# A change to a kernel

A Trainium2 kernel in Tile for eight cores. Each change is traced through the code before it is run; then its result is given, and at the end why.

## The inputs

From the reference program:

~~~python
D_MODEL = 1024
BATCH = 1
SEQ = 1024
DEPTH = 1
MIX_WIDTH = D_MODEL
ATT_WIDTH = MIX_WIDTH // 2
GMLP_WIDTH = MIX_WIDTH - ATT_WIDTH
ATT_HEAD_DIM = 64
N_ATT_HEADS = ATT_WIDTH // ATT_HEAD_DIM
N_GMLP_GROUPS = 8
GMLP_GROUP_DIM = GMLP_WIDTH // N_GMLP_GROUPS
CHUNK = 128
Q_BLOCK = 128
D_FF = 2816
CONV_WIDTH = 3
EPS = 1e-6
Q_END = ATT_WIDTH
K_END = 2 * ATT_WIDTH
V_END = 3 * ATT_WIDTH
U_END = V_END + GMLP_WIDTH
G_END = U_END + GMLP_WIDTH
IN_COLS = G_END + N_ATT_HEADS
kernel_name = "fox_gmlp_convffn_hybrid"
_drawn_inputs = setup_float32
def setup_float32(seed: int = 0) -> dict:
    key = jax.random.key(0)
    ks = jax.random.split(key, 16)
    f32 = jnp.float32
    x = jax.random.normal(ks[0], (BATCH, SEQ, D_MODEL), f32)
    norm_mix_g = 1.0 + 0.02 * jax.random.normal(ks[1], (DEPTH, D_MODEL), f32)
    w_in = jax.random.normal(ks[2], (DEPTH, D_MODEL, IN_COLS), f32) * D_MODEL ** -0.5
    b_forget = 2.0 + 0.5 * jax.random.normal(ks[3], (DEPTH, N_ATT_HEADS), f32)
    gmlp_norm_g = 1.0 + 0.02 * jax.random.normal(ks[4], (DEPTH, GMLP_WIDTH), f32)
    w_spatial = jax.random.normal(ks[5], (DEPTH, N_GMLP_GROUPS, CHUNK, CHUNK), f32) * CHUNK ** -0.5
    b_spatial = 1.0 + 0.1 * jax.random.normal(ks[6], (DEPTH, N_GMLP_GROUPS, CHUNK), f32)
    w_out = jax.random.normal(ks[7], (DEPTH, MIX_WIDTH, D_MODEL), f32) * MIX_WIDTH ** -0.5
    norm_ffn_g = 1.0 + 0.02 * jax.random.normal(ks[8], (DEPTH, D_MODEL), f32)
    w_up = jax.random.normal(ks[9], (DEPTH, D_MODEL, 2 * D_FF), f32) * D_MODEL ** -0.5
    conv_w = jax.random.normal(ks[10], (DEPTH, CONV_WIDTH, 2 * D_FF), f32) * CONV_WIDTH ** -0.5
    conv_b = 0.01 * jax.random.normal(ks[11], (DEPTH, 2 * D_FF), f32)
    w_down = jax.random.normal(ks[12], (DEPTH, D_FF, D_MODEL), f32) * D_FF ** -0.5
    norm_final_g = 1.0 + 0.02 * jax.random.normal(ks[13], (D_MODEL,), f32)
    return {"x": x, "norm_mix_g": norm_mix_g, "w_in": w_in, "b_forget": b_forget,
            "gmlp_norm_g": gmlp_norm_g, "w_spatial": w_spatial, "b_spatial": b_spatial,
            "w_out": w_out, "norm_ffn_g": norm_ffn_g, "w_up": w_up, "conv_w": conv_w,
            "conv_b": conv_b, "w_down": w_down, "norm_final_g": norm_final_g}
def setup_float32(seed=0):
    import zlib
    import numpy as np
    out = dict(_drawn_inputs(seed))
    spreads = {}
    factors = {'norm_mix_g': 3.543,
     'gmlp_norm_g': 8.0,
     'norm_ffn_g': 4.552,
     'conv_b': 22.153,
     'norm_final_g': 7.537}
    for name, (base, spread) in spreads.items():
        noise = np.random.default_rng([zlib.crc32(name.encode()), seed]).standard_normal(out[name].shape)
        drawn = base * np.exp(spread * noise) if base else spread * noise
        out[name] = __import__('jax').numpy.asarray(drawn.astype(out[name].dtype))
    for name, factor in factors.items():
        out[name] = (out[name] * factor).astype(out[name].dtype)
    return out
def setup_inputs():
    return {k: jnp.asarray(v).astype(jnp.bfloat16) for k, v in setup_float32(0).items()}
~~~

## The kernel

This version passes the check below. Lines that stand in the diff are not repeated here, as marked.

~~~python
import concourse.bass as bass
from concourse import mybir
from concourse.kernels.custom_comms.mesh import tile_mesh_allgather_device, tile_mesh_alltoall_device
AF = mybir.ActivationFunctionType
ALU = mybir.AluOpType
AX = mybir.AxisListType
BF = mybir.dt.bfloat16
F32 = mybir.dt.float32
G8 = [list(range(8))]
EPS = 1e-6
NEG = -1.0e30
def input_shard_spec():
    eight = ("core_a", "core_b", "hbm")
    return {
        "w_spatial": (None, eight, None, None),
        "b_spatial": (None, eight, None),
        "gmlp_norm_g": (None, eight),
        "b_forget": (None, eight),
    }
def kernel(tc, ins, outs):
    nc = tc.nc
    out = outs[0][0]
    x = ins["x"][0]
    w_in = ins["w_in"][0]
# ... lines 25 to 95 stand in the diff
                                  in_=ins["conv_w"][0][:, bass.ds(pid * 352 + a * 2816, 352)])
                nc.sync.dma_start(out=cw[3:4, a * 352:(a + 1) * 352],
                                  in_=ins["conv_b"][0:1, bass.ds(pid * 352 + a * 2816, 352)])
        def load_w_out():
            for r in range(0, 8, 4):
                for a in range(2):
                    w_o = w_out[a * 512 + r * 64:a * 512 + r * 64 + 256, :].rearrange("(r p) n -> p r n", p=64)
                    nc.sync.dma_start(out=w_out_sb[a * 64:(a + 1) * 64, r:r + 4], in_=w_o)
        def load_w_up():
            w_up_v = w_up.rearrange("(t p) c -> p t c", p=128)
            for a in range(2):
                nc.sync.dma_start(out=w_up_sb[:, :, a * 352:(a + 1) * 352],
# ... lines 108 to 113 stand in the diff
        def hold(i, ap):
            nc.sync.dma_start(out=gate[:, i:i + 1], in_=ap)
        par = sb.tile([128, 17], F32, name="par")
        bc65 = sb.tile([128, 65], F32, name="bc65")
        wsT = sb.tile([128, 128], BF, name="wsT")
        def params0():
            p0 = ps()
            nc.tensor.matmul(p0[:, 0:17], lhsT=rows[:], rhs=ident[0:17, 0:17], start=True, stop=True)
            nc.vector.tensor_copy(par[:], p0[:, 0:17])
        def params1():
            p1 = ps()
            nc.tensor.matmul(p1[:, 0:65], lhsT=onesb[:], rhs=prow[:, 0:65], start=True, stop=True)
            nc.vector.tensor_copy(bc65[:], p1[:, 0:65])
# ... lines 127 to 142 stand in the diff
        hs0 = [sb.tile([128, 512], BF, name=f"hs0_{h}") for h in range(2)]
        hs = [sb.tile([128, 512], BF, name=f"hsend{h}") for h in range(2)]
        xT = [sb.tile([128, 8, 512], BF, name=f"xT{h}", tag=f"xT{h}") for h in range(2)]
        hr = [sb.tile([128, 8, 512], BF, name=f"hrecv{h}") for h in range(2)]
        orecv = [None, None]
        hc = sb.tile([128, 6, 2 + 1024], BF, name="hc")
        acts = [sb.tile([128, 3, 512], BF, name=f"acts{h}") for h in range(2)]
        actr = [sb.tile([128, 8, 3, 64], BF, name=f"actr{h}") for h in range(2)]
        osend = [sb.tile([128, 512], BF, name=f"os{h}") for h in range(2)]
# ... lines 152 to 171 stand in the diff
        def sumsq(src):
            junk = wk.tile([128, 512], BF, name="junk2", tag="junk2")
            s1 = wk.tile([128, 1], F32, name="s1", tag="s1")
            nc.scalar.activation(junk[:], src, AF.Square, accum_out=s1[:])
            return s1
        def row_rstd(s1):
            p = ps()
            nc.tensor.matmul(p[:, 0:1], lhsT=pairs[:], rhs=s1[:], start=True, stop=True)
            s3 = wk.tile([128, 1], F32, name="s3", tag="s3")
            rsqrt_mean(s3[:], p[:, 0:1], 1024.0)
            return s3
        def norm_transpose(src, s3, gain, dst):
            hn = wk.tile([128, 512], BF, name="hn", tag="hn")
            nc.vector.tensor_scalar(hn[:], src, s3[:], None, ALU.mult)
            tp = ps(BF, (128, 4, 2, 64))
            for d in range(4):
                nc.tensor.transpose(tp[:, d], hn[:, d * 128:(d + 1) * 128], ident[:])
            nc.vector.tensor_tensor(dst.rearrange("p (c d f) -> p d c f", c=2, d=4), tp[:],
                                    gain.rearrange("p (c d) -> p d c", c=2).unsqueeze(3).to_broadcast(
# ... lines 191 to 196 stand in the diff
            tile_mesh_allgather_device(tc, xT[h][:].rearrange("p k (r f) -> p k r f", r=8),
                                       hs0[h][:].rearrange("p (k f) -> p k f", k=8), "R p k f -> S p k R f",
                                       replica_groups=G8)
        def warm(n, src):
            p = ps()
# ... lines 202 to 217 stand in the diff
                nc.vector.tensor_copy(vaug[:, T:T + 2, 0:64], pns[h, tt][:, :, 128:192])
# ... lines 219 to 230 stand in the diff
            nc.scalar.mul(qa[0:64, cols], pq[0:64, :], 0.125)
            nc.vector.tensor_copy(ka[0:64, cols], pq[64:128, :])
        def forget1(h):
            t4 = slice(4 * h, 4 * h + 4)
            ab = wk.tile([128, 4], F32, name="ab", tag="ab")
            ex = wk.tile([128, 4], F32, name="ex", tag="ex")
            ln = wk.tile([128, 4], F32, name="ln", tag="ln")
            mn = wk.tile([128, 4], F32, name="mn", tag="mn")
            nc.vector.tensor_scalar(mn[:], z[:, t4], 0.0, None, ALU.min)
            nc.vector.scalar_tensor_tensor(ab[:], mn[:], 2.0, z[:, t4], ALU.mult, ALU.subtract)
            nc.scalar.activation(ex[:], ab[:], AF.Exp)
            nc.scalar.activation(ln[:], ex[:], AF.Ln, bias=1.0)
            pns[h, "f"] = (ln, mn)
        def forget2(h):
            t4 = slice(4 * h, 4 * h + 4)
            ln, mn = pns[h, "f"]
            nc.vector.tensor_tensor(nlf[:, t4], ln[:], mn[:], ALU.subtract)
            nc.vector.tensor_tensor_scan(pref[:, 4 * h + 1:4 * h + 5], onesf[:, 0:4], nlf[:, t4],
                                         pref[:, 4 * h:4 * h + 1], ALU.mult, ALU.add)
            pc = ps()
# ... lines 251 to 264 stand in the diff
            sq = wk.tile([128, 4, 64], F32, name="sq", tag="sq")
            nc.vector.tensor_tensor(sq[:], uv[:, t4, 64:128], uv[:, t4, 64:128], ALU.mult)
            sg_ss = wk.tile([128, 4], F32, name="sg_ss", tag="sg_ss")
            nc.vector.reduce_sum(sg_ss[:], sq[:], axis=AX.X)
            rs = wk.tile([128, 4], F32, name="sg_rs", tag="sg_rs")
            rsqrt_mean(rs[:], sg_ss[:], 64.0)
            pns[h, "rs"] = rs
            vg = wk.tile([128, 4, 64], F32, name="vg", tag="vg")
            nc.vector.tensor_tensor(vg[:], uv[:, t4, 64:128], bc65[:, 0:64].unsqueeze(1).to_broadcast([128, 4, 64]),
                                    ALU.mult)
            pns[h, "vg"] = vg
        def gmlp1b(h):
            vns[h] = wk.tile([128, 4, 64], BF, name="vn", tag="vn")
            nc.vector.tensor_tensor(vns[h][:], pns[h, "vg"][:],
                                    pns[h, "rs"][:].unsqueeze(2).to_broadcast([128, 4, 64]), ALU.mult)
        def gmlp2(h):
# ... lines 281 to 345 stand in the diff
        s1s, s3s = [None, None], [None, None]
        def stage3a(h):
            p = ps()
            for r in range(8):
                for c in range(2):
                    nc.tensor.matmul(p[c * 64:(c + 1) * 64, :], lhsT=mixr[h][:, r, :],
                                     rhs=w_out_sb[:, r, c * 512:(c + 1) * 512], start=(r == 0), stop=(r == 7))
            nc.vector.tensor_tensor(h2[h][:], p[:], xr[h][:], ALU.add)
            s1s[h] = sumsq(h2[h][:])
        def stage3b(h):
            s3s[h] = row_rstd(s1s[h])
        def stage3c(h):
            norm_transpose(h2[h][:], s3s[h], par[:, 8:16], hs[h][:])
            gather(hr[h][:], hs[h][:])
        def conv_params():
            pw = ps()
            for ct in range(6):
                n = 96 if ct % 3 == 2 else 128
                c0 = (ct // 3) * 352 + (ct % 3) * 128
                nc.tensor.matmul(pw[0:n, ct * 4:ct * 4 + 4], lhsT=cw[:, c0:c0 + n], rhs=ident[0:4, 0:4], start=True,
                                 stop=True)
            for a in range(2):
                nc.vector.tensor_copy(cwT[:, a * 3:a * 3 + 2, :].rearrange("p a b -> p (a b)"),
                                      pw[:, a * 12:a * 12 + 8])
                nc.vector.tensor_copy(cwT[0:96, a * 3 + 2, :], pw[0:96, a * 12 + 8:a * 12 + 12])
            pg = ps()
            for c in range(2):
                nc.tensor.matmul(pg[c * 64:(c + 1) * 64, :], lhsT=onesb[:, 0:64],
                                 rhs=prow[:, 65 + c * 512:65 + (c + 1) * 512], start=True, stop=True)
            nc.scalar.copy(gfin[:], pg[:])
        ys = {}
        def up(h, ft, a):
            b = 2 + h * 512
            n = 96 if ft == 2 else 128
            ct = a * 3 + ft
            c0 = a * 352 + ft * 128
            p = ps()
            for kt in range(8):
                nc.tensor.matmul(p[0:n, :], lhsT=w_up_sb[:, kt, c0:c0 + n], rhs=hr[h][:, :, kt * 64:(kt + 1) * 64],
                                 start=(kt == 0), stop=(kt == 7))
            nc.scalar.copy(hc[0:n, ct, b:b + 512], p[0:n, :])
            y0 = wk.tile([128, 512], BF, name="y0", tag="y0")
            y1 = wk.tile([128, 512], BF, name="y1", tag="y1")
            y2 = wk.tile([128, 512], BF, name="y2", tag="y2")
            nc.scalar.activation(y0[0:n], p[0:n, :], AF.Identity, scale=cwT[0:n, ct, 2:3], bias=cwT[0:n, ct, 3:4])
            nc.vector.scalar_tensor_tensor(y1[0:n], hc[0:n, ct, b - 1:b + 511], cwT[0:n, ct, 1:2], y0[0:n],
                                           ALU.mult, ALU.add)
            nc.vector.scalar_tensor_tensor(y2[0:n], hc[0:n, ct, b - 2:b + 510], cwT[0:n, ct, 0:1], y1[0:n],
                                           ALU.mult, ALU.add)
            ys[a] = y2
        def glu(h, ft):
            n = 96 if ft == 2 else 128
            sl = wk.tile([128, 512], BF, name="sl", tag="sl")
            nc.scalar.activation(sl[0:n], ys[1][0:n], AF.Silu)
            nc.vector.tensor_tensor(acts[h][0:n, ft, :], sl[0:n], ys[0][0:n], ALU.mult)
        def stage4(h):
            for ft in range(3):
                up(h, ft, 1)
                up(h, ft, 0)
                glu(h, ft)
        def exchange3(h):
            tile_mesh_alltoall_device(tc, actr[h][:], acts[h][:].rearrange("p t (s f) -> p t s f", s=8),
                                      "R p t S f -> S p R t f", replica_groups=G8)
        def stage5(h):
            p = ps()
            for r in range(8):
                for t in range(3):
                    n = 96 if t == 2 else 128
                    for c in range(2):
                        nc.tensor.matmul(p[c * 64:(c + 1) * 64, :], lhsT=actr[h][0:n, r, t, :],
                                         rhs=w_dn_sb[r][0:n, t, c * 512:(c + 1) * 512], start=(r == 0 and t == 0),
                                         stop=(r == 7 and t == 2))
            h3 = wk.tile([128, 512], F32, name="h3", tag="h3")
            nc.vector.tensor_tensor(h3[:], p[:], h2[h][:], ALU.add)
            s3 = row_rstd(sumsq(h3[:]))
            nc.vector.scalar_tensor_tensor(osend[h][:], h3[:], s3[:], gfin[:], ALU.mult, ALU.mult)
        def exchange4(h):
            orecv[h] = sb.tile([128, 8, 512], BF, name=f"or{h}", tag=f"xT{h}")
            gather(orecv[h][:], osend[h][:])
            for c in range(2):
                o = out[h * 512:(h + 1) * 512, c * 512:(c + 1) * 512].rearrange("(r p) n -> p r n", p=64)
# ... lines 427 to 512 stand in the diff
                glu(0, ft)
            exchange3(0)
            hold(5, hr[1][0:1, 0, 0:1])
            load_w_dn(4, 8)
            stage4(1)
            exchange3(1)
            nc.scalar.preload_act_table_set("natural_log_exp_and_others")
            stage5(0)
            exchange4(0)
            stage5(1)
            exchange4(1)
~~~

## The check

Each version is built for the chip and then run in the instruction-level simulator with its race detector on. The run must end, and the outputs must be finite and agree with the reference within bounds. A version can fail by a data race, a semaphore race, a deadlock, NaN or inf, wrong values, a read of memory that it has not written, or a refusal by the build. The simulator fills memory that was never written with NaN and refuses most reads of bytes that still belong to an earlier tile. Tile gives a tile its slot at its first write; tiles of one tag take their slots in the order in which the code first writes them, while other ready work may be reordered; a deadlock over slots is found when the kernel is built. The race detector takes semaphore waits and drains, with what follows from them, as order. Queue order serves between TensorE's matmuls and transposes, except in the row-tile case below; on another engine it does not order a compute instruction's write after an earlier compute instruction's read, whatever the distance. It also counts as data races, when nothing orders them, two engines on one PSUM bank and 32-partition quadrant, reads included; two matmuls from different row tiles of one tiling mode into one bank and quadrant; and two Pool instructions in which different Q7 cores both read or both write the same 16 partitions, the cores being counted from each operand's start partition. A wait on an engine's compute instruction covers its earlier compute instructions. Most reads of SBUF or PSUM bytes last written under another tensor's name are refused, padding included.

## Change 1, to the kernel above

~~~diff
--- before.py
+++ after.py
@@ -25,71 +25,67 @@
     w_out = ins["w_out"][0]
     w_up = ins["w_up"][0]
     w_down = ins["w_down"][0]
-    pid = nc.sync.partition_id()
     with tc.sbuf_pool(name="sb", bufs=1) as sb, tc.sbuf_pool(name="wk", bufs=2) as wk, tc.psum_pool(
         name="pp", bufs=8
     ) as pp:
-        def ps(dt=F32, shape=(128, 512)):
-            return pp.tile(list(shape), dt, tag="ps", name="ps")
+        TAGS = {"ps": 5, "nat": 2, "po": 1}
+        def ps(dt=F32, shape=(128, 512), tag="ps"):
+            return pp.tile(list(shape), dt, tag=tag, name=tag, bufs=TAGS[tag])
         identf = sb.tile([128, 128], F32, name="identf")
         ident = sb.tile([128, 128], BF, name="ident")
         triu = sb.tile([128, 128], F32, name="triu")
         onesf = sb.tile([128, 128], F32, name="onesf")
         onesb = sb.tile([1, 128], BF, name="onesb")
         maskq = sb.tile([128, 128], BF, name="maskq")
-        maskk = sb.tile([128, 128], BF, name="maskk")
         pairs = sb.tile([128, 128], F32, name="pairs")
         epst = sb.tile([128, 1], F32, name="epst")
-        sel = sb.tile([128, 2, 3], BF, name="sel")
-        nc.vector.memset(identf[:], 0.0)
-        nc.vector.memset(onesf[:], 1.0)
-        nc.vector.memset(onesb[:], 1.0)
-        nc.vector.memset(epst[:], EPS)
-        nc.vector.memset(sel[:], 0.0)
-        nc.vector.memset(sel[:, 0, 0:2], 1.0)
-        nc.vector.memset(sel[:, 1, 2:3], 1.0)
-        nc.scalar.preload_act_table_set("natural_log_exp_and_others")
-        nc.gpsimd.affine_select(out=identf[:], in_=identf[:], compare_op=ALU.not_equal, fill=1.0, base=0,
-                                pattern=[[-1, 128]], channel_multiplier=1)
-        nc.vector.tensor_copy(ident[:], identf[:])
-        zb = sb.tile([128, 128], BF, name="zb")
-        nc.vector.memset(zb[:], 0.0)
-        nc.gpsimd.affine_select(out=maskq[:], in_=zb[:], compare_op=ALU.is_ge, fill=NEG, base=0,
-                                pattern=[[-1, 128]], channel_multiplier=1)
-        nc.gpsimd.affine_select(out=maskk[:], in_=zb[:], compare_op=ALU.is_ge, fill=NEG, base=0,
-                                pattern=[[1, 128]], channel_multiplier=-1)
-        nc.gpsimd.affine_select(out=triu[:], in_=onesf[:], compare_op=ALU.is_ge, fill=0.0, base=0,
-                                pattern=[[1, 128]], channel_multiplier=-1)
-        nc.vector.tensor_copy(pairs[:], identf[:])
-        nc.vector.tensor_copy(pairs[0:64, 64:128], identf[0:64, 0:64])
-        nc.vector.tensor_copy(pairs[64:128, 0:64], identf[64:128, 64:128])
-        w_in_sb = sb.tile([128, 8, 321], BF, name="w_in_sb")
+        zb = sb.tile([128, 512], BF, name="zb")
+        w_in_sb = sb.tile([128, 8, 321], BF, name="w_in_sb", tag="early0")
         w_out_sb = sb.tile([128, 8, 1024], BF, name="w_out_sb")
         w_up_sb = sb.tile([128, 8, 704], BF, name="w_up_sb")
-        w_dn_sb = [sb.tile([128, 3, 1024], BF, name=f"wd{r}") for r in range(8)]
+        w_dn_sb = [sb.tile([128, 3, 1024], BF, name=f"wd{r}") for r in range(6)] + [None, None]
+        xt = sb.tile([128, 4, 1024], BF, name="xt", tag="early1")
         xr = [sb.tile([128, 512], BF, name=f"xr{h}") for h in range(2)]
         rows = sb.tile([17, 128], BF, name="rows")
         prow = sb.tile([1, 1024 + 65], BF, name="prow")
         cw = sb.tile([4, 704], BF, name="cw")
         wsp = sb.tile([128, 128], BF, name="wsp")
         gate = sb.tile([1, 8], BF, name="gate")
-        for h in range(2):
+        for t in range(4):
+            nc.sync.dma_start(out=xt[:, t, :], in_=x[t * 128:(t + 1) * 128, :])
+        nc.scalar.dma_start(out=rows[0:8, :], in_=ins["norm_mix_g"][0].rearrange("(t p) -> t p", p=128))
+        nc.scalar.dma_start(out=rows[8:16, :], in_=ins["norm_ffn_g"][0].rearrange("(t p) -> t p", p=128))
+        nc.scalar.dma_start(out=rows[16:17, :], in_=ins["b_spatial"][0])
+        nc.scalar.preload_act_table_set("natural_log_exp_and_others")
+        pid = nc.sync.partition_id()
+        nc.vector.memset(identf[:], 0.0)
+        nc.vector.memset(zb[:], 0.0)
+        nc.vector.memset(onesf[:], 1.0)
+        nc.vector.memset(onesb[:], 1.0)
+        nc.vector.memset(epst[:], EPS)
+        nc.gpsimd.affine_select(out=identf[:], in_=identf[:], compare_op=ALU.not_equal, fill=1.0, base=0,
+                                pattern=[[-1, 128]], channel_multiplier=1)
+        nc.vector.tensor_copy(ident[:], identf[:])
+        nc.gpsimd.affine_select(out=maskq[:], in_=zb[:, 0:128], compare_op=ALU.is_ge, fill=NEG, base=0,
+                                pattern=[[-1, 128]], channel_multiplier=1)
+        nc.gpsimd.affine_select(out=triu[:], in_=onesf[:], compare_op=ALU.is_ge, fill=0.0, base=0,
+                                pattern=[[1, 128]], channel_multiplier=-1)
+        nc.vector.tensor_copy(pairs[:], identf[:])
+        nc.vector.tensor_copy(pairs[0:64, 64:128], identf[0:64, 0:64])
+        nc.vector.tensor_copy(pairs[64:128, 0:64], identf[64:128, 64:128])
+        def load_xr(h):
             for c in range(2):
                 nc.sync.dma_start(out=xr[h][c * 64:(c + 1) * 64, :],
                                   in_=x[bass.ds(pid * 64 + h * 512, 64), c * 512:(c + 1) * 512])
-        nc.gpsimd.dma_start(out=rows[0:8, :], in_=ins["norm_mix_g"][0].rearrange("(t p) -> t p", p=128))
-        nc.gpsimd.dma_start(out=rows[8:16, :], in_=ins["norm_ffn_g"][0].rearrange("(t p) -> t p", p=128))
-        nc.gpsimd.dma_start(out=rows[16:17, :], in_=ins["b_spatial"][0])
         w_in_v = w_in.rearrange("(t p) c -> p t c", p=128)
-        for dst, src in ((128, 1536), (192, 2048), (256, 1024)):
-            nc.sync.dma_start(out=w_in_sb[:, :, dst:dst + 64], in_=w_in_v[:, :, bass.ds(pid * 64 + src, 64)])
-        nc.sync.dma_start(out=w_in_sb[:, :, 320:321], in_=w_in_v[:, :, bass.ds(pid + 2560, 1)])
-        for dst, src in ((0, 0), (64, 512)):
-            nc.sync.dma_start(out=w_in_sb[:, :, dst:dst + 64], in_=w_in_v[:, :, bass.ds(pid * 64 + src, 64)])
+        def load_w_in():
+            nc.sync.dma_start(out=w_in_sb[:, :, 320:321], in_=w_in_v[:, :, bass.ds(pid + 2560, 1)])
+            for dst, src in ((128, 1536), (192, 2048), (256, 1024), (0, 0), (64, 512)):
+                nc.sync.dma_start(out=w_in_sb[:, :, dst:dst + 64], in_=w_in_v[:, :, bass.ds(pid * 64 + src, 64)])
         nc.gpsimd.dma_start(out=prow[:, 0:64], in_=ins["gmlp_norm_g"][:, :])
         nc.gpsimd.dma_start(out=prow[:, 64:65], in_=ins["b_forget"][:, :])
+        nc.gpsimd.dma_start(out=wsp[:], in_=ins["w_spatial"][0, 0])
         nc.gpsimd.dma_start(out=prow[:, 65:65 + 1024], in_=ins["norm_final_g"][:].unsqueeze(0))
-        nc.gpsimd.dma_start(out=wsp[:], in_=ins["w_spatial"][0, 0])
         def load_cw():
             for a in range(2):
                 nc.sync.dma_start(out=cw[0:3, a * 352:(a + 1) * 352],
@@ -108,6 +104,8 @@
                                   in_=w_up_v[:, :, bass.ds(pid * 352 + a * 2816, 352)])
         def load_w_dn(r0, r1):
             for r in range(r0, r1):
+                if r >= 6:
+                    w_dn_sb[r] = sb.tile([128, 3, 1024], BF, name=f"wd{r}", tag=f"early{r - 6}")
                 nc.sync.dma_start(out=w_dn_sb[r][:, 0:2, :],
                                   in_=w_down[r * 352:r * 352 + 256, :].rearrange("(t p) n -> p t n", p=128))
                 nc.sync.dma_start(out=w_dn_sb[r][0:96, 2, :], in_=w_down[r * 352 + 256:r * 352 + 352, :])
@@ -127,16 +125,15 @@
             p2 = ps(BF, (128, 1024))
             nc.tensor.transpose(p2[:, 0:128], wsp[:], ident[:])
             nc.vector.tensor_tensor(wsT[:], p2[:, 0:128], triu[:], ALU.mult)
-        qa = sb.tile([67, 1024], BF, name="qa")
-        ka = sb.tile([67, 1024], BF, name="ka")
-        vaug = sb.tile([128, 8, 128], BF, name="vaug")
+        qa = sb.tile([66, 1024], BF, name="qa")
+        ka = sb.tile([66, 1024], BF, name="ka")
+        vaug = sb.tile([128, 8, 65], BF, name="vaug")
         uv = sb.tile([128, 8, 128], BF, name="uv")
         z = sb.tile([128, 8], F32, name="z")
         nlf = sb.tile([128, 8], F32, name="nlf")
         pref = sb.tile([128, 9], F32, name="pref")
-        negc = sb.tile([128, 8], F32, name="negc")
-        chl = sb.tile([128, 8, 3], BF, name="chl")
-        nmx = sb.tile([128, 8, 3], BF, name="nmx")
+        chl = sb.tile([128, 8, 2], BF, name="chl")
+        mixN = [sb.tile([128, 4, 128], BF, name=f"mixN{h}") for h in range(2)]
         mixT = [sb.tile([128, 512], BF, name=f"mixT{h}") for h in range(2)]
         mixr = [sb.tile([128, 8, 64], BF, name=f"mixr{h}") for h in range(2)]
         h2 = [sb.tile([128, 512], F32, name=f"h2_{h}") for h in range(2)]
@@ -152,20 +149,12 @@
         cwT = sb.tile([128, 6, 4], F32, name="cwT")
         gfin = sb.tile([128, 512], F32, name="gfin")
         def fills():
-            nc.vector.memset(vaug[:, :, 64:128], 1.0)
             nc.vector.memset(pref[:, 0:1], 0.0)
-            nc.vector.memset(hc[:, :, 0:2], 0.0)
-            nc.vector.tensor_copy(chl[:, :, 2], onesf[:, 0:8])
-            nc.vector.tensor_copy(nmx[:, :, 0:2], zb[:, 0:16].rearrange("p (a b) -> p a b", a=8))
+            nc.gpsimd.memset(qa[64:66, :], 1.0)
+            nc.gpsimd.memset(vaug[:, :, 64:65], 1.0)
+            nc.gpsimd.memset(hc[:, :, 0:2], 0.0)
             for h in range(2):
-                nc.vector.memset(acts[h][96:128, 2, :], 0.0)
-        def qrows():
-            for h in range(2):
-                pr = ps()
-                for t in range(4):
-                    nc.tensor.matmul(pr[64:67, t * 128:(t + 1) * 128], lhsT=sel[:, 0, :], rhs=ident[:],
-                                     start=True, stop=True)
-                nc.vector.tensor_copy(qa[64:67, h * 512:h * 512 + 512], pr[64:67, :])
+                nc.gpsimd.memset(acts[h][96:128, 2, :], 0.0)
         def rsqrt_mean(dst, src, dim):
             nc.scalar.activation(dst, src, AF.Ln, scale=1.0 / dim, bias=epst[:])
             nc.scalar.activation(dst, dst, AF.Exp, scale=-0.5)
@@ -191,6 +180,19 @@
                                         [128, 4, 2, 64]), ALU.mult)
         def gather(dst, src):
             tile_mesh_allgather_device(tc, dst, src, "R p f -> S p R f", replica_groups=G8)
+        def xtile(t):
+            junk = wk.tile([128, 1024], BF, name="junk4", tag="junk4", bufs=1)
+            s1 = wk.tile([128, 1], F32, name="s1", tag="s1")
+            s3 = wk.tile([128, 1], F32, name="s3", tag="s3")
+            nc.scalar.activation(junk[:], xt[:, t, :], AF.Square, accum_out=s1[:])
+            rsqrt_mean(s3[:], s1[:], 1024.0)
+            hn = wk.tile([128, 1024], BF, name="hn4", tag="pt", bufs=3)
+            nc.vector.tensor_scalar(hn[:], xt[:, t, :], s3[:], None, ALU.mult)
+            tp = ps(BF, (128, 8, 128))
+            for k in range(8):
+                nc.tensor.transpose(tp[:, k], hn[:, k * 128:(k + 1) * 128], ident[:])
+            nc.vector.tensor_tensor(xT[0][:, :, t * 128:(t + 1) * 128], tp[:],
+                                    par[:, 0:8].unsqueeze(2).to_broadcast([128, 8, 128]), ALU.mult)
         def stage0(h):
             s3 = row_rstd(sumsq(xr[h][:]))
             norm_transpose(xr[h][:], s3, par[:, 0:8], hs0[h][:])
@@ -202,16 +204,16 @@
             for i in range(n):
                 nc.tensor.matmul(p[:], lhsT=ident[:], rhs=src, start=(i == 0), stop=(i == n - 1))
         pns = {}
-        def nat(h, tt):
-            pn = ps(F32, (128, 2, 193))
-            for t in range(2):
-                c0 = (2 * tt + t) * 128
-                for kt in range(8):
-                    nc.tensor.matmul(pn[:, t, :], lhsT=xT[h][:, kt, c0:c0 + 128],
-                                     rhs=w_in_sb[:, kt, 128:321], start=(kt == 0), stop=(kt == 7))
-            pns[h, tt] = pn
+        def nat(h, t):
+            if t % 2 == 0:
+                pns[h, t // 2] = ps(F32, (128, 2, 193), "nat")
+            pn = pns[h, t // 2]
+            for kt in range(8):
+                nc.tensor.matmul(pn[:, t % 2, :], lhsT=xT[h][:, kt, t * 128:(t + 1) * 128],
+                                 rhs=w_in_sb[:, kt, 128:321], start=(kt == 0), stop=(kt == 7))
+        def zadd(h, tt):
             T = 4 * h + 2 * tt
-            nc.vector.tensor_scalar(z[:, T:T + 2], pn[:, :, 192], bc65[:, 64:65], None, ALU.add)
+            nc.vector.tensor_scalar(z[:, T:T + 2], pns[h, tt][:, :, 192], bc65[:, 64:65], None, ALU.add)
         def vcopy(h):
             for tt in range(2):
                 T = 4 * h + 2 * tt
@@ -219,12 +221,12 @@
         def gelu(h, tt):
             T = 4 * h + 2 * tt
             nc.scalar.activation(uv[:, T:T + 2, :], pns[h, tt][:, :, 0:128], AF.Gelu_apprx_tanh)
-        def qk(h):
-            pq = ps()
-            for kt in range(8):
-                nc.tensor.matmul(pq[:], lhsT=w_in_sb[:, kt, 0:128], rhs=xT[h][:, kt, :],
+        def qk(h, k0, k1):
+            if k0 == 0:
+                pns[h, "q"] = ps()
+            for kt in range(k0, k1):
+                nc.tensor.matmul(pns[h, "q"][:], lhsT=w_in_sb[:, kt, 0:128], rhs=xT[h][:, kt, :],
                                  start=(kt == 0), stop=(kt == 7))
-            pns[h, "q"] = pq
         def qk_out(h):
             cols = slice(h * 512, h * 512 + 512)
             pq = pns[h, "q"]
@@ -251,14 +253,13 @@
             nc.tensor.matmul(pc[:, 0:4], lhsT=triu[:], rhs=nlf[:, t4], start=True, stop=False)
             nc.tensor.matmul(pc[:, 0:4], lhsT=onesf[:], rhs=pref[:, t4], start=False, stop=True)
             nc.vector.tensor_copy(chl[:, t4, 0], pc[:, 0:4])
-            nc.vector.tensor_copy(negc[:, t4], pc[:, 0:4])
-            nc.vector.tensor_tensor(chl[:, t4, 1], negc[:, t4], chl[:, t4, 0], ALU.subtract)
+            nc.vector.tensor_tensor(chl[:, t4, 1], pc[:, 0:4], chl[:, t4, 0], ALU.subtract)
         def crow(h):
             pr = ps()
             for t in range(4):
-                nc.tensor.matmul(pr[64:67, t * 128:(t + 1) * 128], lhsT=chl[:, 4 * h + t, :], rhs=ident[:],
+                nc.tensor.matmul(pr[64:66, t * 128:(t + 1) * 128], lhsT=chl[:, 4 * h + t, :], rhs=ident[:],
                                  start=True, stop=True)
-            nc.scalar.copy(ka[64:67, h * 512:h * 512 + 512], pr[64:67, :])
+            nc.vector.tensor_copy(ka[64:66, h * 512:h * 512 + 512], pr[64:66, :])
         vns = [None, None]
         def gmlp1a(h):
             t4 = slice(4 * h, 4 * h + 4)
@@ -281,65 +282,52 @@
             t4 = slice(4 * h, 4 * h + 4)
             pm = ps(F32, (128, 4, 64))
             nc.tensor.matmul(pm[:], lhsT=wsT[:], rhs=vns[h][:], start=True, stop=True)
-            sg = wk.tile([128, 4, 64], BF, name="sg", tag="sg")
-            nc.vector.scalar_tensor_tensor(sg[:], pm[:], par[:, 16:17], uv[:, t4, 0:64], ALU.add, ALU.mult)
-            vns[h] = sg
-        def gmlp3(h):
-            sg = vns[h]
-            tp = ps(BF, (128, 4, 128))
-            for t in range(4):
-                nc.tensor.transpose(tp[64:128, t, :], sg[:, t, :], ident[:])
-            nc.vector.tensor_copy(mixT[h][64:128, :].rearrange("p (a b) -> p a b", a=4), tp[64:128])
-        mxs = [wk.tile([128, 4, 2], F32, name="mx", tag="mx") for _ in range(2)]
-        def pass1(h, i):
-            q0 = h * 512 + i * 128
+            nc.vector.scalar_tensor_tensor(mixN[h][:, :, 64:128], pm[:], par[:, 16:17], uv[:, t4, 0:64], ALU.add,
+                                           ALU.mult)
+        pts, ptTs, pos = {}, {}, [None, None]
+        def att_s(h, i):
+            T = 4 * h + i
+            mx = wk.tile([128, 2], F32, name="mx", tag="mx", bufs=3)
+            parts = []
             for c in range(h + 1):
                 w = 512 if c < h else (i + 1) * 128
                 p = ps()
-                nc.tensor.matmul(p[:, 0:w], lhsT=qa[:, q0:q0 + 128], rhs=ka[:, c * 512:c * 512 + w], start=True,
-                                 stop=(c < h))
+                nc.tensor.matmul(p[:, 0:w], lhsT=qa[:, T * 128:T * 128 + 128], rhs=ka[:, c * 512:c * 512 + w],
+                                 start=True, stop=(c < h))
                 if c == h:
                     nc.tensor.matmul(p[:, w - 128:w], lhsT=ident[:], rhs=maskq[:], start=False, stop=True)
-                nc.vector.reduce_max(mxs[h][:, i, c:c + 1], p[:, 0:w], axis=AX.X)
-        def mrow(h):
-            t4 = slice(4 * h, 4 * h + 4)
-            if h == 0:
-                nc.vector.tensor_scalar(nmx[:, t4, 2], mxs[h][:, :, 0], -1.0, None, ALU.mult)
-            else:
-                nc.vector.scalar_tensor_tensor(mxs[h][:, :, 0], mxs[h][:, :, 0], 1.0, mxs[h][:, :, 1], ALU.mult,
-                                               ALU.max)
-                nc.vector.tensor_scalar(nmx[:, t4, 2], mxs[h][:, :, 0], -1.0, None, ALU.mult)
-            pr = ps()
-            for i in range(4):
-                nc.tensor.matmul(pr[64:67, i * 128:(i + 1) * 128], lhsT=nmx[:, 4 * h + i, :], rhs=ident[:],
-                                 start=True, stop=True)
-            nc.scalar.copy(qa[64:67, h * 512:h * 512 + 512], pr[64:67, :])
-        pos, pts = [None, None], {}
-        def pass2(h, j):
-            lo = max(j * 128, h * 512)
-            w = h * 512 + 512 - lo
-            p = ps()
-            diag = j >= 4 * h
-            nc.tensor.matmul(p[:, 0:w], lhsT=ka[:, j * 128:(j + 1) * 128], rhs=qa[:, lo:lo + w], start=True,
-                             stop=not diag)
-            if diag:
-                nc.tensor.matmul(p[:, 0:128], lhsT=ident[:], rhs=maskk[:], start=False, stop=True)
-            pt = wk.tile([128, 512], BF, name="pt", tag="pt", bufs=4)
-            nc.scalar.activation(pt[:, 0:w], p[:, 0:w], AF.Exp, bias=negc[:, j:j + 1])
-            pts[h, j] = pt
-        def pv(h, j):
-            lo = max(j * 128, h * 512)
-            w = h * 512 + 512 - lo
-            if j == 0:
-                pos[h] = ps()
-            nc.tensor.matmul(pos[h][:, 512 - w:512], lhsT=vaug[:, j, :], rhs=pts[h, j][:, 0:w], start=(j == 0),
-                             stop=(j == 4 * h + 3))
-        def finish_att(h):
-            lg = wk.tile([64, 512], F32, name="lg", tag="lg", bufs=1)
-            rec = wk.tile([64, 512], F32, name="rec", tag="rec", bufs=1)
-            nc.scalar.activation(lg[:], pos[h][64:128, :], AF.Ln)
-            nc.scalar.activation(rec[:], lg[:], AF.Exp, scale=-1.0)
-            nc.vector.tensor_tensor(mixT[h][0:64, :], pos[h][0:64, :], rec[:], ALU.mult)
+                nc.vector.reduce_max(mx[:, c:c + 1], p[:, 0:w], axis=AX.X, negate=True)
+                parts.append((p, c, w))
+            if h:
+                nc.vector.tensor_tensor(mx[:, 0:1], mx[:, 0:1], mx[:, 1:2], ALU.min)
+            pt = wk.tile([128, 1024], BF, name="pt", tag="pt", bufs=3)
+            for p, c, w in parts:
+                nc.scalar.activation(pt[:, c * 512:c * 512 + w], p[:, 0:w], AF.Exp, bias=mx[:, 0:1])
+            pts[h, i] = pt
+        def att_t(h, i):
+            n = 4 * h + i + 1
+            tp = ps(BF, (128, 1024))
+            for j in range(n):
+                nc.tensor.transpose(tp[:, j * 128:(j + 1) * 128], pts[h, i][:, j * 128:(j + 1) * 128], ident[:])
+            pT = wk.tile([128, 1024], BF, name="ptT", tag="ptT", bufs=3)
+            nc.vector.tensor_copy(pT[:, 0:n * 128], tp[:, 0:n * 128])
+            ptTs[h, i] = pT
+        def att_v(h, i):
+            n = 4 * h + i + 1
+            if i == 0:
+                pos[h] = ps(F32, (128, 4, 65), "po")
+            for j in range(n):
+                nc.tensor.matmul(pos[h][:, i, :], lhsT=ptTs[h, i][:, j * 128:(j + 1) * 128], rhs=vaug[:, j, :],
+                                 start=(j == 0), stop=(j == n - 1))
+        def finish_mix(h):
+            rec = wk.tile([128, 4], F32, name="rec", tag="rec")
+            nc.vector.reciprocal(rec[:], pos[h][:, :, 64])
+            nc.vector.tensor_tensor(mixN[h][:, :, 0:64], pos[h][:, :, 0:64],
+                                    rec[:].unsqueeze(2).to_broadcast([128, 4, 64]), ALU.mult)
+            tp = ps(BF, (128, 4, 128))
+            for t in range(4):
+                nc.tensor.transpose(tp[:, t, :], mixN[h][:, t, :], ident[:])
+            nc.vector.tensor_copy(mixT[h][:].rearrange("p (a b) -> p a b", a=4), tp[:])
         def exchange1(h):
             tile_mesh_alltoall_device(tc, mixr[h][:], mixT[h][:].rearrange("p (s f) -> p s f", s=8),
                                       "R p S f -> S p R f", replica_groups=G8)
@@ -427,86 +415,101 @@
                 nc.sync.dma_start(out=o, in_=orecv[h][c * 64:(c + 1) * 64])
         E = mybir.EngineType
         with tc.manual_schedule(engines={E.PE, E.Activation, E.DVE, E.SP}):
+            fills()
+            warm(6, zb[:])
             params0()
-            stage0(0)
+            xtile(0)
+            xtile(1)
+            load_xr(1)
+            load_w_in()
+            xtile(2)
             stage0(1)
+            xtile(3)
+            params1()
+            load_xr(0)
             load_cw()
             hold(0, xT[1][0:1, 0, 0:1])
             load_w_out()
-            fills()
-            params1()
-            qrows()
-            warm(4, hs0[1][:])
-            nat(0, 0)
-            nat(0, 1)
+            for t in range(4):
+                nat(0, t)
+                if t % 2:
+                    zadd(0, t // 2)
             forget1(0)
-            qk(0)
+            qk(0, 0, 5)
+            forget2(0)
+            qk(0, 5, 8)
             gelu(0, 0)
             gelu(0, 1)
-            forget2(0)
             vcopy(0)
-            nat(1, 0)
+            nc.scalar.preload_act_table_set("natural_log_exp_and_others")
             qk_out(0)
             crow(0)
-            gelu(1, 0)
-            for i in range(4):
-                pass1(0, i)
+            nat(1, 0)
+            gmlp1a(0)
+            att_s(0, 0)
+            att_s(0, 1)
             nat(1, 1)
-            gelu(1, 1)
-            mrow(0)
-            nc.scalar.preload_act_table_set("natural_log_exp_and_others")
-            gmlp1a(0)
+            att_s(0, 2)
+            gmlp1b(0)
+            att_t(0, 0)
+            gmlp2(0)
+            att_s(0, 3)
+            zadd(1, 0)
+            att_t(0, 1)
+            nat(1, 2)
+            att_t(0, 2)
+            att_v(0, 0)
+            att_v(0, 1)
+            nat(1, 3)
+            zadd(1, 1)
+            att_t(0, 3)
             forget1(1)
-            qk(1)
-            gmlp1b(0)
-            pass2(0, 0)
-            gmlp2(0)
-            pass2(0, 1)
-            forget2(1)
-            pv(0, 0)
-            pass2(0, 2)
-            pv(0, 1)
-            gmlp3(0)
-            pass2(0, 3)
-            pv(0, 2)
-            qk_out(1)
-            pv(0, 3)
-            crow(1)
-            finish_att(0)
+            att_v(0, 2)
+            qk(1, 0, 4)
+            att_v(0, 3)
+            finish_mix(0)
             exchange1(0)
             hold(2, mixr[0][0:1, 0, 0:1])
             load_w_up()
+            forget2(1)
+            qk(1, 4, 8)
+            gelu(1, 0)
+            gelu(1, 1)
             vcopy(1)
-            for i in range(4):
-                pass1(1, i)
+            nc.scalar.preload_act_table_set("natural_log_exp_and_others")
+            qk_out(1)
+            crow(1)
+            att_s(1, 0)
             gmlp1a(1)
+            att_s(1, 1)
             gmlp1b(1)
-            mrow(1)
+            att_t(1, 0)
+            stage3a(0)
+            att_v(1, 0)
             gmlp2(1)
-            gmlp3(1)
-            stage3a(0)
-            pass2(1, 0)
+            att_s(1, 2)
             stage3b(0)
-            pass2(1, 1)
-            pv(1, 0)
+            att_t(1, 1)
             stage3c(0)
-            for j in range(2, 8):
-                pass2(1, j)
-                pv(1, j - 1)
-            pv(1, 7)
-            finish_att(1)
+            att_v(1, 1)
+            att_s(1, 3)
+            att_t(1, 2)
+            att_v(1, 2)
+            conv_params()
+            att_t(1, 3)
+            att_v(1, 3)
+            finish_mix(1)
             exchange1(1)
             hold(3, mixr[1][0:1, 0, 0:1])
             load_w_dn(0, 2)
-            conv_params()
+            up(0, 0, 1)
             stage3a(1)
-            stage3b(1)
             hold(4, hr[0][0:1, 0, 0:1])
             load_w_dn(2, 4)
-            up(0, 0, 1)
+            up(0, 0, 0)
+            stage3b(1)
+            glu(0, 0)
             stage3c(1)
-            up(0, 0, 0)
-            glu(0, 0)
             for ft in (1, 2):
                 up(0, ft, 1)
                 up(0, ft, 0)
~~~

### Trace

1. The diff, hunk by hunk.
 - `pid` moves after the `xt` loads. `ps()` takes tags: ps 5, nat 2, po 1 banks.
 - `maskk`, `sel`, `negc` and `nmx` go. `zb` becomes [128,512].
 - `w_in_sb` takes tag early0 and the new `xt` takes early1. `wd6` and `wd7` are later tiles of those tags.
 - The `rows` loads move to the scalar queue. `load_xr` and `load_w_in` become functions.
 - `qa`/`ka` get 66 rows, `vaug` 65 columns, `chl` 2 columns. `mixN` is new.
 - `fills` moves four kinds of memset to `nc.gpsimd`. `qrows` goes.
 - `xtile` builds `xT[0]` locally. `nat`, `zadd` and `qk` are split.
 - Attention becomes `att_s`, `att_t`, `att_v`, `finish_mix`. The schedule is rewritten.

2. PSUM budget: 5+2+1 = 8 banks. `nat` takes 2·193·4 = 1544 bytes, `po` 4·65·4 = 1040, `tp` BF (128,1024) 2048. Each fits one bank.

3. Does a second group's start flag spoil a first group in `nat` or `po`? In `nat`, t=0 runs kt 0..7 to its end before t=1 starts. The Trainium skill's PSUM page says `first_mm` clears bits, not data, so the finished column block keeps its sums. `att_v` likewise ends group i before i+1 starts. Closed.

4. Can slots deadlock? Tag nat: `nat(1,0)` takes the slot of `pns[0,0]`, whose readers `zadd(0,0)`, `gelu(0,0)` and `vcopy(0)` are all issued earlier. `nat(1,2)` does the same with `pns[0,1]`. Tag po: `att_v(1,0)` comes after `finish_mix(0)`. Tag ps: `qk(1,0,4)` holds one bank until `qk_out(1)`; between lie `finish_mix(0)`'s `tp` and `forget2(1)`'s `pc`, one at a time. `att_s(1,i)` holds two. Five suffice.

5. SBUF tags. `pt` has 3 slots: `att_s(0,3)` is the fourth tile, and `att_t(0,0)`, reader of the first, is issued before it. The four `hn4` tiles are read by transposes inside `xtile`. `ptT`: `att_t(0,3)` follows `att_v(0,0)`. For h=1, at most two `pt` tiles wait at once. `mx` is consumed inside `att_s`. Nothing waits on a later line.

6. early0 and early1: `w_in_sb` is last read in `qk(1,4,8)`, `xt` in `xtile(3)`; `load_w_dn(4,8)` comes long after. `wd7` writes rows 0:96 of its third block, and `stage5` reads `0:n` with n=96, so no old `xt` bytes are read. Space: roughly +22 KiB for `xt`, `pt`, `ptT`, `junk4`, `mixN` and small ones, against −18 KiB for `wd6`, `wd7`, `lg`, `rec`, `sg`, `vaug`. Growth is a few KiB.

7. Are the attention values right? Score = q·k/8 plus `ka` rows 64:66 (high and low part of the sum) times `qa` ones. The query's own term is constant along a row and cancels. `maskq` keeps p ≥ f, query on the partition. `negate=True` makes `mx` −max, and `ALU.min` of two negated maxima is the negated larger one. For h=1, i=0: c=0 fills 0:512, c=1 fills 512:640; n=5 gives 640 columns transposed. For i=3: 1024 and n=8. `vaug[...,64]`=1 yields the row sum. `mixN` columns 64:128 come from `gmlp2`, issued before `finish_mix` in both halves. Values agree.

8. `xtile`: `tp[:, k]` is feature block k by 128 tokens; `par[:, 0:8]` is the gain per block. The gather's layout "p k (r f)" puts token r·64+f in the same column, so `xT[0]` has the old meaning. `hs0[0]` is neither written nor read. `xr[0]` is loaded before `stage3a(0)`.

9. Operand legality. `chl[:, t4, 1]` takes one PSUM input and one SBUF input. `pr[64:66]` starts on a quadrant. `po` is read by VectorE only. Gpsimd memsets touch SBUF only. ACT and DVE reads of one nat bank concern one tile, which is ordered by bank. All legal.

10. The gpsimd memsets. The lines are `nc.gpsimd.memset(qa[64:66, :], 1.0)`, then `nc.gpsimd.memset(vaug[:, :, 64:65], 1.0)`, `hc[:, :, 0:2]`, and `acts[h][96:128, 2, :]`. Before, Pool computed only `affine_select` over 128 partitions, in the printed lines. Does the change make different Q7 cores write one group of 16 partitions? Counting from the operand's start, `qa[64:66]` is core 0 writing in partitions 64–79. `vaug[:]` starts at 0, so core 4 writes 64–79. `hc[:]` has cores 6 and 7 on 96–111 and 112–127. `acts[0][96:128]` has cores 0 and 1 on those two groups. The earlier `affine_select` into `triu` puts core 4 on 64–79 too.

11. Does a wait stand between them? The memsets write five different tiles, none written earlier and none read by Pool. No operand makes one wait on another, so no printed dependency yields a semaphore wait or drain between neighbours. The Trainium skill's GPSIMD page says completion does not hold back the next Pool instruction: a core starts N+1 when its own share of N is done. Pool queue order therefore does not order core 0's write after core 4's. The check counts two Pool instructions with different cores writing the same 16 partitions as a data race, and its wording does not ask for the same bytes. By that wording, `qa` against `vaug` and `hc` against `acts` meet the condition.

12. Can later waits cover it? `att_s(0,0)` waits on the `qa` memset from the TensorE side, and the exchange waits on `acts`; neither is a wait by Pool between the memsets. Pool is outside `manual_schedule`'s engine set, so its instructions may be reordered, but `qa` and the first `acts` fill still have full-partition Pool neighbours. Whether Tile adds a wait for such pairs unasked is not printed.

13. Weighing. Slots, banks, values and old-byte reads close. The fault left is the unordered set of partition-offset Pool memsets in `fills`, met at the start of the schedule. Its uncertainty is whether the detector ignores disjoint bytes, or Tile puts a wait there. The forecast is a data race among the Pool memsets.

Verdict before the run: it fails with a data race (chance of passing: 40 in 100).

### Result

The version passed the check.

## Why change 1 passed

A near version was refused by the build:

~~~text
ValueError: Not enough space for pool "wk" with 41.65625 kb per partition, max_allocated=0 in MemoryType.SB. There was 28.03125 kb per partition left
Pool allocated at kernel.py:33
~~~

From that version to this one:

~~~diff
--- before.py
+++ after.py
@@ -41,9 +41,9 @@
         epst = sb.tile([128, 1], F32, name="epst")
         zb = sb.tile([128, 512], BF, name="zb")
-        w_in_sb = sb.tile([128, 8, 321], BF, name="w_in_sb")
+        w_in_sb = sb.tile([128, 8, 321], BF, name="w_in_sb", tag="early0")
         w_out_sb = sb.tile([128, 8, 1024], BF, name="w_out_sb")
         w_up_sb = sb.tile([128, 8, 704], BF, name="w_up_sb")
-        w_dn_sb = [sb.tile([128, 3, 1024], BF, name=f"wd{r}") for r in range(8)]
-        xt = [sb.tile([128, 1024], BF, name=f"xt{t}") for t in range(4)]
+        w_dn_sb = [sb.tile([128, 3, 1024], BF, name=f"wd{r}") for r in range(6)] + [None, None]
+        xt = sb.tile([128, 4, 1024], BF, name="xt", tag="early1")
         xr = [sb.tile([128, 512], BF, name=f"xr{h}") for h in range(2)]
         rows = sb.tile([17, 128], BF, name="rows")
@@ -53,5 +53,5 @@
         gate = sb.tile([1, 8], BF, name="gate")
         for t in range(4):
-            nc.sync.dma_start(out=xt[t][:], in_=x[t * 128:(t + 1) * 128, :])
+            nc.sync.dma_start(out=xt[:, t, :], in_=x[t * 128:(t + 1) * 128, :])
         nc.scalar.dma_start(out=rows[0:8, :], in_=ins["norm_mix_g"][0].rearrange("(t p) -> t p", p=128))
         nc.scalar.dma_start(out=rows[8:16, :], in_=ins["norm_ffn_g"][0].rearrange("(t p) -> t p", p=128))
@@ -105,4 +105,6 @@
         def load_w_dn(r0, r1):
             for r in range(r0, r1):
+                if r >= 6:
+                    w_dn_sb[r] = sb.tile([128, 3, 1024], BF, name=f"wd{r}", tag=f"early{r - 6}")
                 nc.sync.dma_start(out=w_dn_sb[r][:, 0:2, :],
                                   in_=w_down[r * 352:r * 352 + 256, :].rearrange("(t p) n -> p t n", p=128))
@@ -180,11 +182,11 @@
             tile_mesh_allgather_device(tc, dst, src, "R p f -> S p R f", replica_groups=G8)
         def xtile(t):
-            junk = wk.tile([128, 1024], BF, name="junk4", tag="junk4")
+            junk = wk.tile([128, 1024], BF, name="junk4", tag="junk4", bufs=1)
             s1 = wk.tile([128, 1], F32, name="s1", tag="s1")
             s3 = wk.tile([128, 1], F32, name="s3", tag="s3")
-            nc.scalar.activation(junk[:], xt[t][:], AF.Square, accum_out=s1[:])
+            nc.scalar.activation(junk[:], xt[:, t, :], AF.Square, accum_out=s1[:])
             rsqrt_mean(s3[:], s1[:], 1024.0)
-            hn = wk.tile([128, 1024], BF, name="hn4", tag="hn4")
-            nc.vector.tensor_scalar(hn[:], xt[t][:], s3[:], None, ALU.mult)
+            hn = wk.tile([128, 1024], BF, name="hn4", tag="pt", bufs=3)
+            nc.vector.tensor_scalar(hn[:], xt[:, t, :], s3[:], None, ALU.mult)
             tp = ps(BF, (128, 8, 128))
             for k in range(8):
~~~

What the near version lacked was SBUF space. It was refused because pool "wk" needed 41.65625 kb per partition with 28.03125 kb left, 13.625 kb too much.

The lines that differ recover more than that. `xt` is one 8 KiB tile under `tag="early1"`. `w_in_sb`, 8·321·2 = 5136 bytes, sits under `early0`. The later `wd6` and `wd7`, 6144 bytes each, take those two tags. A tag's slot is sized to its largest tile, so the separate cost falls from 25616 to 14336 bytes, before padding. In "wk", `junk4` drops to one buffer (2 KiB saved) and `hn4` joins tag `pt` (4 KiB saved at two buffers). Together that is about 17 KiB.

Sharing is sound because `qk(1, 4, 8)`, the last reader of `w_in_sb`, and `xtile(3)`, the last reader of `xt`, are issued well before `load_w_dn(4, 8)`. Nothing they need depends on `wd6` or `wd7`. `stage5` reads only `0:n` of each block, with n=96 in the third, and the two DMAs write all of that.

The Pool memsets in `fills()` also ran without a report.

The trace in hindsight. Step 13 went wrong; the core counts of step 10 stand. Step 11 says "no printed dependency yields a semaphore wait or drain between neighbours" and that the condition is met. From this, step 13 assumed that pairs such as `qa[64:66]` against `vaug` would be left unordered and reported. The run reported no race; whether a wait stood there or the detector did not count these pairs is not shown. Step 12 itself admitted that Tile's waits were not printed, yet step 13 forecast a data race.

The printed code did show that these memsets write separate tiles with no shared bytes. Whether the pairs are ordered on a chip was not run.

Step 6 reached the shared tags, and its rough sum, "+22 KiB" against "−18 KiB", is close to a recount by tile sizes. It set that growth against no figure for the room left, and it did not name the 1008 bytes by which `early0` grows over `w_in_sb`. Its order argument and its reading of `0:n` hold. Step 1 is off by one in "four kinds of memset": `fills` moves three, those of `vaug`, `hc` and `acts`, while the memset of `qa[64:66, :]` is new and replaces the work of `qrows`.

To carry over. When a change adds staging buffers to a nearly full SBUF, add each tag at its largest tile times its buffers, and check that the last reader of the early tile is issued before the late tile's first write.
